# A change to a kernel

A Trainium2 kernel in raw Bass. Each change is traced through the code before it is run; then its result is given, and at the end why.

## The inputs

From the reference program:

~~~python
D_MODEL = 1024
BATCH = 1
SEQ = 1024
DEPTH = 1
DEC_BATCH = 8
DEC_SEQ = 8
PAST_LEN = 256
PAGE_SIZE = 128
POOL_WIDTH = D_MODEL // 4
SGU_WIDTH = D_MODEL // 4
ATT_WIDTH = D_MODEL // 2
MIX_WIDTH = POOL_WIDTH + SGU_WIDTH + ATT_WIDTH
POOL_WINDOWS = (2, 4, 8, 16)
POOL_GROUPS = len(POOL_WINDOWS)
POOL_GROUP_DIM = POOL_WIDTH // POOL_GROUPS
POOL_WMAX = max(POOL_WINDOWS)
POOL_BUF = POOL_WMAX - 1
SGU_GROUPS = 4
SGU_GROUP_DIM = SGU_WIDTH // SGU_GROUPS
SGU_CHUNK = 128
N_HEADS = 8
HEAD_DIM = ATT_WIDTH // N_HEADS
N_KV = 2
REP = N_HEADS // N_KV
N_BRANCH = 3
CMP_BLOCK = 32
CMP_HIDDEN = 2 * HEAD_DIM
SEL_BLOCK = 64
CMP_PER_SEL = SEL_BLOCK // CMP_BLOCK
N_SEL = 16
WINDOW = 512
Q_BLOCK = 128
FORCED_SCORE = 1e4
IN_WIDTH = POOL_WIDTH + 2 * SGU_WIDTH + ATT_WIDTH + N_BRANCH * 2 * N_KV * HEAD_DIM + N_HEADS * N_BRANCH
N_BUCKETS = 32
REL_MAX_DIST = 128
N_EXPERTS = 16
N_GROUPS = 4
EXPERTS_PER_GROUP = N_EXPERTS // N_GROUPS
TOP_K = 2
D_EXPERT = 512
LN_EPS = 1e-5
~~~

The reference program's inputs, by name, type and shape:

~~~text
x_prompt: float32 [1, 1024, 1024]
x_sample: float32 [8, 8, 1024]
cache_cmp_kv: float32 [1, 20, 128, 2, 2, 64]
cache_sel_kv: float32 [1, 20, 128, 2, 2, 64]
state_win_kv: float32 [1, 8, 256, 2, 2, 64]
state_pool: float32 [1, 8, 15, 256]
page_table: int32 [8, 2]
c_prompt: float32 [1, 1024]
c_sample: float32 [8, 1024]
w_in: float32 [1, 1024, 2072]
w_out: float32 [1, 1024, 1024]
pool_w: float32 [1, 4, 64, 64]
pool_scale: float32 [1, 256]
sgu_ln_g: float32 [1, 256]
sgu_ln_b: float32 [1, 256]
sgu_w: float32 [1, 4, 128, 128]
sgu_b: float32 [1, 4, 128]
cmp_pe: float32 [1, 2, 32, 64]
cmp_w1: float32 [1, 2, 2048, 128]
cmp_w2: float32 [1, 2, 128, 64]
rel_bias: float32 [32, 8]
w_mod: float32 [1, 1024, 6144]
b_mod: float32 [1, 6144]
ln_g: float32 [1, 2, 1024]
ln_b: float32 [1, 2, 1024]
router_w: float32 [1024, 16]
router_b: float32 [16]
moe_w_gate: float32 [1, 16, 1024, 512]
moe_w_up: float32 [1, 16, 1024, 512]
moe_w_down: float32 [1, 16, 512, 1024]
~~~

## The kernel

This version passes the check below. Parts that the changes do not touch are left out, as marked.

~~~python
import math
from contextlib import ExitStack
import numpy as np
import concourse.bass as bass
from concourse import mybir
F32, F32R, BF16, I32 = mybir.dt.float32, mybir.dt.float32r, mybir.dt.bfloat16, mybir.dt.int32
ALU, ACT, AX = mybir.AluOpType, mybir.ActivationFunctionType, mybir.AxisListType
P = 128
D = 1024
KT = D // P
SEQ, NB, JS = 1024, 8, 8
NS = NB * JS
NP_TILES = SEQ // P
NT = NP_TILES + 1
# ... lines 15 to 136 left out
    c.w_hi, c.w_lo01 = allocate(c, 0, ("w_hi", 4 * PART, F32R), ("w_lo01", 2 * PART, F32R))
# ... lines 138 to 150 left out
    c.sem = lambda name: ctx.enter_context(nc.semaphore(name))
# ... lines 152 to 254 left out
def mod_vector(c, dve, v):
# ... lines 256 to 261 left out
    if v == 4:
# ... lines 263 to 265 left out
        shift, scale, offset = c.modb[:, 3, :], c.ln1_g, c.ln1_b
# ... lines 267 to 269 left out
        ins = dve.tensor_tensor(m, m, scale, ALU.mult)
# ... lines 271 to 314 left out
def block_projection(c):
    nc, t, sem = c.nc, c.t, c.early_sem
    smp = NP_TILES
# ... lines 318 to 355 left out
    with nc.Block() as block:
        @block.sync
        def _(sp):
            w_src = t["w_in"][0].rearrange("(k p) n -> p k n", p=P)
            def load_x(i):
# ... lines 361 to 363 left out
                src = t["x_prompt"][0, i * P:(i + 1) * P, :] if i < smp else t["x_sample"].rearrange("b j d -> (b j) d")
# ... lines 365 to 434 left out
        def _(pool):
            def store_a(i):
                T, s = tile_rows(i), i % 2
                pool.wait_ge(z_act, i + 1)
                for name, br, at in (("cmp", 0, 0), ("sel", 1, 2 * P)):
                    if i < smp:
# ... lines 441 to 445 left out
            def store_b(i):
# ... lines 447 to 449 left out
                if i < smp:
# ... lines 451 to 454 left out
                if 4 <= i < smp:
# ... lines 456 to 459 left out
                if i == smp:
# ... lines 461 to 479 left out
            pool.dma_start(t["o_sgu_s"][0].rearrange("b j w -> (b j) w"), c.vn[smp % 2][0:NS, :]).then_inc(sgv_out, 16)
# ... lines 481 to 495 left out
        def _(pe):
# ... lines 497 to 568 left out
            def gating(i):
# ... lines 570 to 575 left out
                w = c.sgu_wT if i < smp else c.sgu_wS
# ... lines 577 to 652 left out
            for n in range(N_GROUPS_T):
                group(n)
                if n == 0:
                    gating(smp)
# ... lines 657 to 668 left out
        def _(act):
# ... lines 670 to 686 left out
            def h_part(i):
# ... lines 688 to 692 left out
                if i < smp:
                    for k in range(4):
                        a = act.activation(h[:, k, :], c.bank(2 * (i % 2))[:, k * P:(k + 1) * P], ACT.Identity,
                                           bias=c.modT[:, k, 0:1], scale=c.modT[:, KT + k, 0:1])
# ... lines 697 to 755 left out
            for n in range(N_GROUPS_T):
                if n >= 2:
                    for j, w in enumerate(CUTS):
# ... lines 759 to 763 left out
                        else:
                            act.activation(c.qT[:, n - 4, toks], piece_bank(pc)[:, 0:w], ACT.Identity, scale=SCALE)\
# ... lines 766 to 778 left out
        def _(dve):
# ... lines 780 to 788 left out
            def h_values(i):
# ... lines 790 to 793 left out
                if i < smp:
# ... lines 795 to 799 left out
                for half in range(2):
# ... lines 801 to 803 left out
                    scale, shift = (c.modT[:, KT * v + 4 * half:KT * v + 4 * half + 4, 1:9].unsqueeze(3).to_broadcast([P, 4, NB, JS])
                                    for v in (1, 0))
                    linked(dve.tensor_tensor(dst, src, scale, ALU.mult))
# ... lines 807 to 814 left out
            def keys_out(n):
# ... lines 816 to 818 left out
                dst = c.k_first[:, st, :] if i == 0 else c.k_raw[:, st, i * P:i * P + T] if i < smp else c.k_sample[:, st, :]
                dve.tensor_copy(dst, c.bank(6)[:, 0:T]).then_inc(kT_evac, 1)
            def gated(i):
# ... lines 822 to 824 left out
                if i < smp:
# ... lines 826 to 830 left out
            def normed(i):
                n = 2 * NT + i
                T = tile_rows(i)
                z, vn = stage_bank(n)[0:T, 0:PW], c.vn[i % 2][0:T, :]
                dve.wait_ge(z_ready, n + 1)
                linked(dve.bn_stats(stats[0:T, :], z))
                linked(dve.bn_aggr(mv[0:T, :], stats[0:T, :]))
                dve.tensor_scalar(mv[0:T, 1:2], mv[0:T, 1:2], EPS, None, ALU.add).then_inc(st_ready, 1)
                dve.wait_ge(sqrt_done, i + 1)
                linked(dve.reciprocal(rstd[0:T, :], rstd[0:T, :]))
                if i >= 2:
                    dve.wait_ge(sg_ready, i - 1)
                dve.tensor_scalar(vn, z, mv[0:T, 0:1], rstd[0:T, :], ALU.subtract, ALU.mult).then_inc(z_dve, 1)
                dve.wait_ge(z_dve, i + 1)
                if i == 0:
                    dve.wait_ge(small_in, 16 * 11)
                linked(dve.tensor_tensor(vn, vn, c.lnv_g[0:T, :], ALU.mult))
                dve.tensor_tensor(vn, vn, c.lnv_b[0:T, :], ALU.add).then_inc(vn_ready, 1)
# ... lines 849 to 932 left out
            for i in range(NT):
                normed(i)
# ... lines 935 to 944 left out
            for n in range(N_GROUPS_T):
                if n == 0:
                    mod_vector(c, dve, 5)
                    gated(smp)
# ... lines 949 to 1074 left out
def block_prompt_attention(c):
    nc, t, sem = c.nc, c.t, c.sem
# ... lines 1077 to 1115 left out
        sem(n) for n in ("ps_ps", "ps_ev", "pexp_ev", "pt_ps", "pr_dve", "pr_act", "pv_ps", "po_ev", "cs_ev", "ce_ev",
                         "cn_ev", "cf_ev", "cf_wide", "window_set", "p_link", "pc_zero"))
# ... lines 1118 to 1161 left out
    for n in range(N + 4):
# ... lines 1163 to 1174 left out
        if is_last_pair(n - 3):
            turn_number(("scale", prompt_at(n - 3) // 4), True)
# ... lines 1177 to 1196 left out
    with nc.Block() as block:
# ... lines 1198 to 1224 left out
        def _(pe):
# ... lines 1226 to 1338 left out
            def sample_out():
# ... lines 1340 to 1368 left out
            def scale_turn(b):
                what = ("scale", b)
# ... lines 1371 to 1376 left out
            for n in range(N + 4):
# ... lines 1378 to 1402 left out
                if n == out_step:
                    sample_out()
# ... lines 1405 to 1409 left out
        def _(pool):
# ... lines 1411 to 1419 left out
            for b in range(2 * NP_TILES):
                pool.wait_ge(cf_ev, b + 1)
                if b >= 2:
                    pool.wait_ge(t_ps, number["scale", b - 2] + 1)
                pool.tensor_copy(cf_wide[b % 2], cf[b % 2].unsqueeze(2).to_broadcast([P, NH, HD])).then_inc(wide, 1)
        @block.scalar
        def _(act):
            def exponentials(n):
# ... lines 1428 to 1436 left out
                for g in range(2):
                    act.wait_ge(s_ev, 2 * (first_piece[n + 1] - 1) + g + 1)
                    x = pb[n % 3][:, g, 0:w]
                    act.activation(x, x, ACT.Exp, bias=mx[:, at + g:at + g + 1], scale=-1.0, accum_out=sums[g]).then_inc(e_ev, 1)
# ... lines 1441 to 1478 left out
            for n in range(N + 5):
# ... lines 1480 to 1485 left out
                if is_last_pair(n - 4):
                    b = prompt_at(n - 4) // 4
                    what = ("scale", b)
# ... lines 1489 to 1508 left out
        def _(dve):
# ... lines 1510 to 1559 left out
            def branch_result(b):
                i, br = TILE_ORDER[b // 2], b % 2
                dve.wait_ge(r_act, act_upto[number["scale", b] + 1])
# ... lines 1563 to 1635 left out
            def sample_out():
# ... lines 1637 to 1665 left out
            for n in range(N + 5):
# ... lines 1667 to 1695 left out
                if n == out_step:
                    sample_out()
# ... lines 1698 to 1709 left out
def block_output(c):
    nc, t, sem = c.nc, c.t, c.sem
# ... lines 1712 to 1732 left out
        sem(n) for n in ("oo_ps", "oo_ev", "o_mean", "o_var", "x1_ready", "h2_ready", "ot_ps", "ot_ev", "r_ps", "r_ev", "o_link"))
    wo_hi, wo_lo, mix_hi, mix_lo, squared, eps_set = (sem(n) for n in ("wo_hi", "wo_lo", "mix_hi", "mix_lo", "o_squared", "o_eps"))
    p_ev, s_ps, pick_set = sem("o_parts"), sem("o_sums"), sem("o_pick")
    smp = NP_TILES
    tiles = (smp,) + tuple(range(smp))
    with nc.Block() as block:
        @block.sync
        def _(sp):
# ... lines 1741 to 1743 left out
            def load_x(s):
                i = tiles[s]
                T = tile_rows(i)
                src = t["x_prompt"][0, i * P:(i + 1) * P, :] if i < smp else t["x_sample"].rearrange("b j d -> (b j) d")
# ... lines 1748 to 1770 left out
        def _(pe):
            def project(s, first):
                i = tiles[s]
                if first == 0:
# ... lines 1775 to 1778 left out
                    if i < smp:
                        pe.wait_ge(mix_lo, i + 1)
                for k in range(first, first + 4):
                    if i == 0:
                        pe.wait_ge(wo_lo, k + 1)
                    for n in range(2):
                        if i == smp:
# ... lines 1786 to 1832 left out
        def _(act):
# ... lines 1834 to 1851 left out
            def variance(s):
                T = tile_rows(tiles[s])
                act.wait_ge(mean_ready, s + 1)
                act.activation(squares[0:T, :], t0[0:T, :], ACT.Square, bias=less32[0:T, :], scale=1.0 / 32,
# ... lines 1856 to 1864 left out
            for s in range(NT + 2):
# ... lines 1866 to 1871 left out
                if 2 <= s + 1 < smp:
# ... lines 1873 to 1875 left out
        def _(dve):
# ... lines 1877 to 1887 left out
            def residual(s):
                i = tiles[s]
                T = tile_rows(i)
                if i == smp:
                    dve.wait_ge(vec2_in, 48)
                if s == 1:
                    dve.wait_ge(g1_in, 16)
                dve.wait_ge(o_ps, s + 1)
                b = (s % 2) * 1024
                if i < smp:
                    dve.tensor_tensor(t0[0:T, :], c.psum[0:T, b:b + D], g1[0:T, :], ALU.mult).then_inc(o_ev, 1)
                else:
                    dve.tensor_tensor(t0[0:T, 0:512], c.psum[0:T, b:b + 512], g1s[0:T, 0:512], ALU.mult)
                    dve.tensor_tensor(t0[0:T, 512:], c.psum[NS:P, b:b + 512], g1s[0:T, 512:], ALU.mult).then_inc(o_ev, 1)
                dve.wait_ge(o_ev, s + 1)
                dve.wait_ge(c.x1_in[s], 16)
                linked(dve.scalar_tensor_tensor(out=t0[0:T, :], in0=x1[s % 2][0:T, :], scalar=ALPHA, in1=t0[0:T, :],
                                                op0=ALU.mult, op1=ALU.add, accum_out=total[0:T, :]))
                dve.tensor_scalar(less32[0:T, :], total[0:T, :], -1.0 / (32 * D), None, ALU.mult).then_inc(mean_ready, 1)
                linked(dve.tensor_scalar(less[0:T, :], total[0:T, :], -1.0 / D, None, ALU.mult))
            def normed(s):
                i = tiles[s]
                T = tile_rows(i)
                if s == 1:
                    dve.wait_ge(vec_in, 32)
                dve.wait_ge(var_ready, s + 1)
                linked(dve.reciprocal(rstd[0:T, :], var[0:T, :]))
                if s >= 2:
                    dve.wait_ge(h2_out, 16 * (s - 1))
                    dve.wait_ge(t_ps, s - 1)
                out = t2[s % 2][0:T, :]
                linked(dve.scalar_tensor_tensor(out=out, in0=t0[0:T, :], scalar=less[0:T, :],
                                                in1=(scale2 if i < smp else scale2s)[0:T, :], op0=ALU.add, op1=ALU.mult))
                dve.scalar_tensor_tensor(out=out, in0=out, scalar=rstd[0:T, :], in1=(shift2 if i < smp else shift2s)[0:T, :],
                                         op0=ALU.mult, op1=ALU.add).then_inc(h2_ready, 1)
                if s == 0:
                    dve.wait_ge(ln_in, 32)
                out = x1[s % 2][0:T, :]
                linked(dve.scalar_tensor_tensor(out=out, in0=t0[0:T, :], scalar=less[0:T, :], in1=lng[0:T, :],
                                                op0=ALU.add, op1=ALU.mult))
                dve.scalar_tensor_tensor(out=out, in0=out, scalar=rstd[0:T, :], in1=lnb[0:T, :],
                                         op0=ALU.mult, op1=ALU.add).then_inc(x1_ready, 1)
# ... lines 1930 to 1943 left out
            for s in range(NT + 2):
                if s < NT:
                    residual(s)
                if s >= 2:
                    logits(s - 2)
                if s < NT:
                    normed(s)
                if 2 <= s + 1 < smp:
                    low_parts(s + 1)
            dve.wait_ge(r_ev, NT)
def block_routing(c):
    nc, t, sem = c.nc, c.t, c.sem
# ... lines 1956 to 1965 left out
    strict, before, place_n, tile_at, row = new(P), new(NE, NE), new(P), new(NT), new(1)
# ... lines 1967 to 1994 left out
        sem(n) for n in ("sig_ready", "cnt_ready", "cnt_ps", "before_ps", "dest_ready", "ids_ps", "tab_ready", "r_link",
                         "picked", "chosen", "place_set", "first_ps", "first_id", "consts_in"))
    c.hi_done = [sem(f"hi_done{p}") for p in range(3)]
    c.a_ps, c.down_done = sem("a_ps"), sem("down8_done")
    c.id_set, c.fetches, c.xb_in = sem("id_set"), sem("fetches"), sem("xb_in")
    with nc.Block() as block:
# ... lines 2001 to 2127 left out
        def _(pe):
# ... lines 2129 to 2153 left out
            mm.then_inc(c.down_done, 1)
# ... lines 2155 to 2171 left out
def block_experts(c):
    nc, t, sem = c.nc, c.t, c.sem
# ... lines 2174 to 2178 left out
        sem(n) for n in ("x8_ps", "x8_hi", "x8_lo", "gate8_done", "up8_done", "silu8", "a_ready",
                         "a_hi", "a_lo", "y_act", "y_second", "y_out"))
    a_ps, down_done = c.a_ps, c.down_done
# ... lines 2182 to 2186 left out
    used = (gate_done, up_done, down_done)
# ... lines 2188 to 2213 left out
    with nc.Block() as block:
# ... lines 2215 to 2236 left out
                fetch(s)
            pool.wait_ge(xb_in, slots(pool) * 16 + 16)
        @block.tensor
        def _(pe):
            def turn_x(s):
                pe.wait_ge(xb_in, s * 16 + 16)
                for k in range(KT):
                    mm = pe.transpose(c.bank(4 + k // 4)[:, (k % 4) * P:(k % 4 + 1) * P], xb[:, k * P:(k + 1) * P], c.ident)
                mm.then_inc(x_ps, 1)
            def short_products(out, left, at, nk, step):
                low, skip = (c.w_lo01, 0) if step == DE else (c.w_lo2, 2 * PART)
                steps = [(k, l, w, o) for k in range(nk) for l, w, o in ((0, c.w_hi, 0), (0, low, skip), (1, c.w_hi, 0))]
                for n, (k, l, w, o) in enumerate(steps):
                    mm = pe.matmul(out, left[l][:, k * P:(k + 1) * P], w[:, bass.ds(at - o + k * step, 512)],
                                   start=n == 0, stop=n == len(steps) - 1)
                return mm
            def product(p, e):
                pe.wait_ge(c.lo_done[p], e * 2 + 2)
                short_products(c.bank(p), xT, place(p, 0), KT, DE).then_inc(used[p], 1)
            def turn_a(n):
                pe.wait_ge(a_ready, n + 2)
                for f in range(4):
                    mm = pe.transpose(c.bank(6)[:, f * P:(f + 1) * P], a[:, f * P:(f + 1) * P], c.ident)
                mm.then_inc(a_ps, 1)
            def down(n, e):
                pe.wait_ge(a_lo, n + 3)
                pe.wait_ge(c.lo_done[2], e * 2 + 2)
                pe.wait_ge(y_act, n + 1)
                pe.wait_ge(y_second, n + 1)
                at = e % 2 * PART + place(2, 0)
                for m in range(2):
                    mm = short_products(c.bank(2 + m), aT, at + 512 * m, 4, D)
                mm.then_inc(down_done, 1)
            turn_x(0)
            zero = pe.value_load(c.slot_e[0:1, 0:1], min_val=0, max_val=NE - 1)
            pe.wait_ge(x_lo, 1)
            product(0, zero)
            product(1, zero)
            turn_x(1)
            with pe.Fori(1, slots(pe)) as s:
                e = pe.value_load(c.slot_e[0:1, bass.ds(s, 1)], min_val=0, max_val=NE - 1)
                e_last = pe.value_load(c.slot_e[0:1, bass.ds(s - 1, 1)], min_val=0, max_val=NE - 1)
                pe.wait_ge(x_lo, s + 1)
                pe.wait_ge(sil, s)
                product(0, e)
                turn_a(s - 1)
                product(1, e)
                turn_x(s + 1)
                down(s - 1, e_last)
            n = slots(pe)
            turn_a(n - 1)
            down(n - 1, pe.value_load(c.slot_e[0:1, bass.ds(n - 1, 1)], min_val=0, max_val=NE - 1))
        @block.scalar
        def _(act):
            def split(p, e, odd, begun):
                if p < 2:
                    act.wait_ge(used[p], begun)
                for h in range(2):
                    act.wait_ge(c.raw_in[p][h], e * 16 + 16)
                    o, at = PART * p + h * PART // 2, place(p, odd) + h * PART // 2
                    act.copy(c.w_hi[:, at:at + PART // 2], c.raw[:, o:o + PART // 2]).then_inc(hi_done[p], 1)
            def x_part(s):
                act.wait_ge(x_ps, s + 1)
                for h in range(2):
                    ins = act.copy(xT[0][:, 512 * h:512 * h + 512], c.bank(4 + h))
                ins.then_inc(x_hi, 1)
            def aT_part(s):
                act.wait_ge(a_ps, s + 1)
                act.wait_ge(a_hi, s + 1)
                act.copy(aT[0], c.bank(6)).then_inc(a_hi, 1)
            def y_part(s):
                act.wait_ge(y_act, s + 1)
                act.wait_ge(y_second, s + 1)
                act.dma_start(c.y_d[bass.ds(s * MB, MB), :], y).then_inc(y_out, 16)
            def gate_rows(s):
                act.wait_ge(y_out, s * 16 + 16)
                act.activation(y, c.gate_row, ACT.Identity, scale=is_prompt[:, bass.ds(s, 1)],
                               bias=is_sample[:, bass.ds(s, 1)]).then_inc(gated, 1)
            def slot(s, among):
                act.wait_ge(gate_done, s + 1)
# ... lines 2317 to 2329 stand in the diff
                x_part(0)
                act.wait_ge(g2_in, 16)
                act.wait_ge(kinds_set, 1)
                for h in range(2):
                    act.wait_ge(c.raw_in[2][h], 16)
                    at = PART * 2 + h * PART // 2
                    act.copy(c.w_hi[:, at:at + PART // 2], c.raw[:, at:at + PART // 2]).then_inc(hi_done[2], 1)
            expert_loop(act, first, slot, split)
            n = slots(act)
            aT_part(n)
            gate_rows(n)
            y_part(n)
            act.wait_ge(y_out, n * 16 + 32)
            act.sem_inc(fetches, 1)
        @block.vector
        def _(dve):
            def split(p, e, odd, begun, halves=range(2)):
                for h in halves:
                    dve.wait_ge(hi_done[p], e * 2 + 1 + h)
                    o, at = PART * p + h * PART // 2, place(p, odd) + h * PART // 2
                    low = c.w_lo01[:, at:at + PART // 2] if p < 2 else c.w_lo2[:, at - 2 * PART:at - 2 * PART + PART // 2]
                    dve.tensor_tensor(low, c.raw[:, o:o + PART // 2],
                                      c.w_hi[:, at:at + PART // 2].bitcast(F32), ALU.subtract).then_inc(c.lo_done[p], 1)
            def x_part(s):
                dve.wait_ge(x_hi, s + 1)
                for h in range(2):
                    cols = slice(512 * h, 512 * h + 512)
                    ins = dve.tensor_tensor(xT[1][:, cols], c.bank(4 + h), xT[0][:, cols].bitcast(F32), ALU.subtract)
                ins.then_inc(x_lo, 1)
            def aT_part(s):
                dve.wait_ge(a_hi, s + 2)
                dve.wait_ge(a_lo, s + 1)
                dve.tensor_tensor(aT[1], c.bank(6), aT[0].bitcast(F32), ALU.subtract).then_inc(a_lo, 1)
            def y_part(s):
                dve.wait_ge(down_done, s + 1)
                dve.wait_ge(gated, s + 1)
                dve.tensor_tensor(y[:, 0:512], c.bank(2), y[:, 0:512], ALU.mult).then_inc(y_act, 1)
                dve.tensor_tensor(y[:, 512:], c.bank(3), y[:, 512:], ALU.mult).then_inc(y_second, 1)
            def first():
                split(0, 0, 0, None, (1,))
                x_part(0)
                dve.memset(is_prompt[:, 0:1], 1.0)
                dve.memset(is_sample[:, 0:1], 0.0)
                dve.tensor_scalar(is_prompt[:, 1:], c.ids_i[:, 0:MAX_SLOTS], float(SEQ), None, ALU.is_lt)
                dve.tensor_scalar(is_sample[:, 1:], c.ids_i[:, 0:MAX_SLOTS], float(SEQ), None, ALU.is_ge).then_inc(kinds_set, 1)
                split(1, 0, 0, None)
                split(2, 0, 0, None)
            def slot(s, among):
                aT_part(s)
                among(0)
                dve.wait_ge(sil, s + 1)
                dve.wait_ge(up_done, s + 1)
                dve.tensor_tensor(a, c.bank(1), sg, ALU.mult).then_inc(a_ready, 1)
                x_part(s + 1)
                among(1)
                y_part(s)
                among(2)
            dve.sem_inc(a_ready, 1)
            dve.sem_inc(a_lo, 1)
            expert_loop(dve, first, slot, split)
            aT_part(slots(dve))
            y_part(slots(dve))
def block_combine(c):
    nc, t, sem = c.nc, c.t, c.sem
    RY = NT
    def part(n, count=1):
        return c.combine[:, D * n:D * (n + count)]
    yy = [[part(2 * s + k) for k in range(2)] for s in range(RY)]
    acc = [part(2 * RY + s) for s in range(2)]
    NN = 6
    nrm = [part(2 * RY + 2 + s) for s in range(NN)]
    g2s = part(2 * RY + 2 + NN)
    x1 = c.raw[:, 0:NT * D].rearrange("p (i d) -> p i d", i=NT)
    lng2, lnb2 = (c.raw[:, D * (NT + n):D * (NT + n + 1)] for n in range(2))
    o = (2 * RY + 3 + NN) * D
    squares = part(2 * RY + 3 + NN)
    o += D
# ... lines 2407 to 2413 stand in the diff
    b_done, d_done, y_sum, sum_ready, less_done, squared, var_ready, eps_set, link, half_sum = (
        sem(n) for n in ("b9_done", "d9_done", "y9_sum", "m9_ready", "less9_done", "s9_squared", "v9_ready", "e9_set", "l9", "h9_sum"))
    smp = NP_TILES
    ON_DVE = 2
    with nc.Block() as block:
        @block.tensor
        def _(pe):
            for i in range(ON_DVE, NT):
                T = tile_rows(i)
                pe.wait_ge(d_done, i + 1 - ON_DVE)
                pe.wait_ge(y_in[i % RY], 32 * (i // RY + 1))
                if i >= 4 + ON_DVE:
                    pe.wait_ge(sum_ready, i - 3)
                for n in range(2):
                    for k in range(2):
                        mm = pe.matmul(c.bank(2 * (i % 4) + n)[0:T, :], diag[0:T, i, k, 0:T],
                                       yy[i % RY][k][0:T, 512 * n:512 * n + 512], start=(k == 0), stop=(k == 1))
                mm.then_inc(y_sum, 1)
        @block.gpsimd
        def _(pool):
            def fetch(i):
                T = tile_rows(i)
                for k in range(2):
                    pool.indirect_dma_start(yy[i % RY][k][0:T, :], None, c.y_d,
                                            bass.IndirectOffsetOnAxis(ap=c.dest_y[0:T, i, k:k + 1], axis=0)).then_inc(y_in[i % RY], 16)
            for i in range(RY):
                fetch(i)
            for i in range(smp):
                pool.wait_ge(scaled, i + 1)
                pool.dma_start(t["o_y_p"][0, i * P:(i + 1) * P, :], nrm[i % NN],
                               accum_op=ALU.add).then_inc(done[i] if i < reused else once_out, 16)
        @block.scalar
        def _(act):
            act.wait_ge(shares, 1)
            for i in range(ON_DVE, NT):
                T = tile_rows(i)
                for k in range(2):
                    a = act.activation(diag[0:T, i, k, :], c.ident[0:T, :], ACT.Identity, scale=c.xw[0:T, i, k:k + 1])
                a.then_inc(d_done, 1)
            act.wait_ge(y_in[1], 32)
            act.activation(yy[1][0], yy[1][0], ACT.Identity, scale=c.xw[:, 1, 0:1]).then_inc(half_sum, 1)
            act.wait_ge(eps_set, 1)
            def scale(i):
                act.wait_ge(n_ready, i + 1)
                act.activation(nrm[i % NN], nrm[i % NN], ACT.Identity, scale=st[:, 24 * (i % 2) + 16:24 * (i % 2) + 17]).then_inc(scaled, 1)
# ... lines 2459 to 2464 stand in the diff
                act.wait_ge(less_done, 2 * i + 1)
                act.activation(squares[0:T, :], acc[i % 2][0:T, :], ACT.Square, bias=q[:, 8:9], scale=1.0 / 32,
# ... lines 2467 to 2474 stand in the diff
            def linked(ins):
                links[0] += 1
                ins.then_inc(link, 1)
                dve.wait_ge(link, links[0])
            def residual(i):
                T = tile_rows(i)
                ac = acc[i % 2][0:T, :]
                if i < ON_DVE:
                    dve.wait_ge(y_in[i], 32)
                    first = yy[i][0][0:T, :]
                    if i == 0:
                        linked(dve.tensor_scalar(first, first, c.xw[0:T, i, 0:1], None, ALU.mult))
                    else:
                        dve.wait_ge(half_sum, 1)
                    linked(dve.scalar_tensor_tensor(out=ac, in0=yy[i][1][0:T, :], scalar=c.xw[0:T, i, 1:2], in1=first,
                                                    op0=ALU.mult, op1=ALU.add))
                    total = ac
                else:
                    dve.wait_ge(y_sum, i + 1 - ON_DVE)
                    total = c.psum[0:T, D * (i % 4):D * (i % 4) + D]
                if i == smp:
                    linked(dve.tensor_tensor(ac, total, g2s[0:T, :], ALU.mult))
                    total = ac
                dve.wait_ge(c.x1_in[i], 32)
                q = st[0:T, 24 * (i % 2):24 * (i % 2) + 24]
                dve.scalar_tensor_tensor(out=ac, in0=x1[0:T, i, :], scalar=ALPHA, in1=total, op0=ALU.mult, op1=ALU.add,
                                         accum_out=q[:, 0:1]).then_inc(sum_ready, 1)
            def normed(i):
                T = tile_rows(i)
                q = st[0:T, 24 * (i % 2):24 * (i % 2) + 24]
                out = nrm[i % NN][0:T, :]
                if i >= NN:
                    dve.wait_ge(done[i - NN], 16)
                dve.wait_ge(less_done, 2 * i + 2)
                linked(dve.scalar_tensor_tensor(out=out, in0=acc[i % 2][0:T, :], scalar=q[:, 4:5], in1=lng2[0:T, :],
                                                op0=ALU.add, op1=ALU.mult))
                dve.wait_ge(var_ready, i + 1)
                if i < smp:
                    if i >= 2:
                        dve.wait_ge(scaled, i - 1)
# ... lines 2515 to 2543 stand in the diff
INPUTS = ("x_prompt", "x_sample", "cache_cmp_kv", "cache_sel_kv", "state_win_kv", "state_pool", "page_table",
          "c_prompt", "c_sample", "w_in", "w_out", "pool_w", "pool_scale", "sgu_ln_g", "sgu_ln_b", "sgu_w", "sgu_b",
          "cmp_pe", "cmp_w1", "cmp_w2", "rel_bias", "w_mod", "b_mod", "ln_g", "ln_b", "router_w", "router_b",
          "moe_w_gate", "moe_w_up", "moe_w_down")
OUTPUTS = (("o_y_p", (1, SEQ, D)), ("o_y_s", (NB, JS, D)),
           ("o_cmp_p", (1, 1, SEQ, 2, NKV, HD)), ("o_cmp_s", (1, NB, JS, 2, NKV, HD)),
           ("o_sel_p", (1, 1, SEQ, 2, NKV, HD)), ("o_sel_s", (1, NB, JS, 2, NKV, HD)),
           ("o_win_p", (1, 1, 512, 2, NKV, HD)), ("o_win_s", (1, NB, PAST, 2, NKV, HD)),
           ("o_pool_p", (1, 1, PBUF, PW)), ("o_pool_s", (1, NB, PBUF, PW)), ("o_sgu_s", (1, NB, JS, PW)))
def build_program(nc, t):
    with ExitStack() as ctx:
        c = setup(nc, ctx, t)
        for part in BLOCKS:
            part(c)
        while c.stacks:
            c.stacks.pop().close()
def kernel(**inputs):
    import concourse.bacc as bacc
    from concourse.bass_utils import run_bass_kernel_spmd
    nc = bacc.Bacc("TRN2", target_bir_lowering=False, num_devices=1)
    arrays, t = {}, {}
    made = constants()
    for name in INPUTS + CONST_INPUTS:
        a = np.ascontiguousarray(made[name] if name in made else inputs[name])
        arrays[f"in_{name}"] = a
        t[name] = nc.dram_tensor(f"in_{name}", a.shape, mybir.dt.from_np(a.dtype), kind="ExternalInput").ap()
    for name, shape in OUTPUTS:
        t[name] = nc.dram_tensor(f"out_{name}", shape, F32, kind="ExternalOutput").ap()
    build_program(nc, t)
    r = run_bass_kernel_spmd(nc, [arrays], core_ids=[0])
    return tuple(r.results[0][f"out_{name}"] for name, _ in OUTPUTS)
~~~

## The check

Each version is built for the chip and then run in the instruction-level simulator with its race detector on. The run must end, and the outputs must be finite and agree with the reference within bounds. A version can fail by a data race, a semaphore race, a deadlock, NaN or inf, wrong values, a read of memory that it has not written, or a refusal by the build. The simulator fills memory that was never written with NaN and refuses most reads of bytes that still belong to an earlier tile.

## Change 1, to the kernel above

~~~diff
--- before.py
+++ after.py
@@ -2317,13 +2317,13 @@
                 act.wait_ge(a_ready, s + 1)
                 act.activation(sg, c.bank(0), ACT.Silu).then_inc(sil, 1)
                 aT_part(s)
-                gate_rows(s)
                 among(0)
                 act.wait_ge(up_done, s + 1)
                 x_part(s + 1)
+                gate_rows(s)
                 among(1)
+                among(2)
                 y_part(s)
-                among(2)
             act.sem_inc(y_out, 16)
             act.sem_inc(a_hi, 1)
             def first():
@@ -2407,7 +2407,7 @@
     st, eps, both = c.combine[:, o:o + 48], c.combine[:, o + 48:o + 49], c.combine[:, o + 49:o + 49 + NT]
     shares = sem("y9_shares")
     diag = c.combine[:, o + 64:o + 64 + NT * 2 * P].rearrange("p (i k q) -> p i k q", i=NT, k=2)
-    n_ready, scaled, sample_out, once_out = sem("n9_ready"), sem("n9_scaled"), sem("y9_sample"), sem("y9_once")
+    n_ready, scaled, sample_out, half_out, once_out = sem("n9_ready"), sem("n9_scaled"), sem("y9_sample"), sem("y9_half"), sem("y9_once")
     y_in = [sem(f"y9_in{s}") for s in range(RY)]
     reused = NT - NN
     done = [sem(f"y9_out{s}") for s in range(reused)]
@@ -2459,6 +2459,8 @@
             for i in range(NT):
                 T = tile_rows(i)
                 q = st[0:T, 24 * (i % 2):24 * (i % 2) + 24]
+                if i == smp:
+                    scale(i - 1)
                 act.wait_ge(sum_ready, i + 1)
                 act.activation(q[:, 8:9], q[:, 0:1], ACT.Identity, scale=-1.0 / (32 * D)).then_inc(less_done, 1)
                 act.activation(q[:, 4:5], q[:, 0:1], ACT.Identity, scale=-1.0 / D).then_inc(less_done, 1)
@@ -2467,8 +2469,10 @@
                                accum_out=q[:, 12:13]).then_inc(squared, 1)
                 act.wait_ge(squared, i + 1)
                 act.activation(q[:, 12:13], q[:, 12:13], ACT.Sqrt, bias=eps[0:T, :]).then_inc(var_ready, 1)
-                if i >= 1:
+                if 1 <= i < smp:
                     scale(i - 1)
+            act.wait_ge(b_done, 1)
+            act.dma_start(t["o_y_s"].rearrange("b j d -> (b j) d")[:, 0:512], nrm[smp % NN][0:NS, 0:512]).then_inc(half_out, 16)
         @block.vector
         def _(dve):
             links = [0]
@@ -2515,29 +2519,34 @@
                     dve.reciprocal(q[:, 16:17], q[:, 12:13]).then_inc(n_ready, 1)
                     return
                 linked(dve.reciprocal(q[:, 16:17], q[:, 12:13]))
-                dve.scalar_tensor_tensor(out=out, in0=out, scalar=q[:, 16:17], in1=lnb2[0:T, :],
-                                         op0=ALU.mult, op1=ALU.add).then_inc(b_done, 1)
+                for n in range(2):
+                    dve.scalar_tensor_tensor(out=out[:, 512 * n:512 * n + 512], in0=out[:, 512 * n:512 * n + 512],
+                                             scalar=q[:, 16:17], in1=lnb2[0:T, 512 * n:512 * n + 512],
+                                             op0=ALU.mult, op1=ALU.add).then_inc(b_done, 1)
             dve.memset(eps, EPS).then_inc(eps_set, 1)
             linked(dve.tensor_tensor(both, c.xw[:, :, 0], c.xw[:, :, 1], ALU.add))
             linked(dve.reciprocal(both, both))
             dve.tensor_tensor(c.xw, c.xw, both.unsqueeze(2).to_broadcast([P, NT, 2]), ALU.mult).then_inc(shares, 1)
             dve.wait_ge(shares, 1)
             dve.wait_ge(c.v_in, 48)
-            for i in range(NT):
+            for i in range(smp):
                 residual(i)
                 if i >= 1:
                     normed(i - 1)
+            normed(smp - 1)
+            residual(smp)
             normed(smp)
         @block.sync
         def _(sp):
             sp.dma_start(g2s[0:NS, :], sample_rows(c, 5)).then_inc(c.v_in, 16)
-            sp.wait_ge(b_done, 1)
-            sp.dma_start(t["o_y_s"].rearrange("b j d -> (b j) d"), nrm[smp % NN][0:NS, :]).then_inc(sample_out, 16)
+            sp.wait_ge(b_done, 2)
+            sp.dma_start(t["o_y_s"].rearrange("b j d -> (b j) d")[:, 512:], nrm[smp % NN][0:NS, 512:]).then_inc(sample_out, 16)
             sp.wait_ge(c.out_done, c.out_total)
             for s in range(reused):
                 sp.wait_ge(done[s], 16)
             sp.wait_ge(once_out, 16 * (smp - reused))
             sp.wait_ge(sample_out, 16)
+            sp.wait_ge(half_out, 16)
 BLOCKS = (block_projection, retire_early_semaphores, memory_attention, block_prompt_attention, memory_output, block_output, memory_routing, block_routing,
           memory_experts, block_experts, memory_combine, block_combine)
 CONST_INPUTS = ("ident", "onehot", "cph1", "share", "cph2", "cph3", "cph4")
~~~

### Trace

1. The diff in order.
 - Hunk 1 (`block_experts`, scalar `slot`): `gate_rows(s)` moves from before `among(0)` to after `x_part(s + 1)`, and `among(2)` moves from after `y_part(s)` to before it. It touches `y`, `gated`, `y_out`, `c.w_hi` part 2 and `hi_done[2]`.
 - Hunk 2 (`block_combine`): a new semaphore `half_out`.
 - Hunk 3 (scalar): `scale(i - 1)` goes to the head of the trip when `i == smp`. It touches `n_ready`, `scaled`, `nrm` and `st`.
 - Hunk 4 (scalar): the tail scale is limited to `1 <= i < smp`. A DMA of the left 512 columns of `nrm[smp % NN]` follows `b_done` 1.
 - Hunk 5 (vector): the last sample write is split into two halves, each incrementing `b_done`, and `normed(smp - 1)` now precedes `residual(smp)`.
 - Hunk 5 (sync): waits `b_done` 2, stores the right half, and waits `half_out`.

2. `gate_rows` moved. It waits `y_out >= s*16+16`. `act.sem_inc(y_out, 16)` gives the first 16 and each `y_part` DMA another, so slot s waits for the store of slot s-1. That store is issued at the end of the previous trip, so writing `y` stays safe. The consumer is DVE `y_part(s)`, with `dve.wait_ge(gated, s + 1)`. Can the later position close a cycle?
 - ACT must first pass `up_done >= s+1` and `x_ps >= s+2`.
 - PE in trip s runs `product(0, e)`, `turn_a(s - 1)`, `product(1, e)`, `turn_x(s + 1)`, then `down(s - 1)`. Only the last waits for `y_act`, with `n+1 = s`, which DVE `y_part(s-1)` supplies.
 - DVE `y_part(s)` follows `among(1)`, which needs ACT's `among(1)`; ACT reaches that without DVE's `y_part(s)`.

 There is no cycle.

3. `among(2)` moved: progress. For p = 2, ACT `split` waits only `c.raw_in[2][h] >= e*16+16`. The loader is left out, but the raw buffer can be freed by `lo_done[2]` of the previous expert, which DVE made in an earlier trip. On the printed lines, no increment it needs comes from ACT's own later `y_part(s)`. DVE's `among(2)` follows its `y_part(s)`, which needs `gated` (already issued) and `down_done`. No deadlock is visible.

4. `among(2)` moved: what did its old place protect? The write is `act.copy(c.w_hi[:, at:at + PART // 2], ...)` with `at = place(p, odd) + ...`. `w_hi` has 4 parts. The reader is `down(n, e)`, with `at = e % 2 * PART + place(2, 0)`, so part 2 is double buffered by expert parity. The protection in `split` is `if p < 2: act.wait_ge(used[p], begun)`; for p = 2 there is no wait on `used[2]`, which is `down_done`.
 Before the change, ACT ran `y_part(s)` first. That waits `y_act >= s+1`; DVE increments `y_act` after `dve.wait_ge(down_done, s + 1)`. One increment of `down_done` comes from the routing block, so s+1 means `down(s-1)` has finished. After the change this chain comes after the split.

5. Does `down(s-1)` read the same half of the double buffer? Parts 0 and 1 have a single buffer, so the split for the next expert belongs to the last slot of the current one; `expert_loop` itself is left out.
 - Expert e with two slots, s-1 and s: `down(s-1, e)` reads parity e and the split writes parity e+1. These are disjoint.
 - Expert e with one slot s, and e-1 in slot s-1: `down(s-1, e-1)` reads parity e-1, and ACT writes expert e+1, of the same parity. These are the same bytes. For example, with e=3, s=5: PE in trip 5 reads expert 2's half for `down(4, 2)` while ACT writes expert 4's high parts into it.

 Is the one-slot case met? 1088 tokens at `TOP_K` 2 give 2176 rows over 16 experts, 136 on average. If a slot has 128 rows (as the 128-row `xb` transposes suggest), ordinary scatter about that mean leaves some inner expert at or below one slot.

6. Does some other wait still order ACT after `down(s-1)`? ACT's waits in trip s before the split are:
 - `gate_done` s+1 and `up_done` s+1: products issued by PE before `down(s-1)`.
 - `a_ready` s+1: DVE in trip s-1.
 - `a_ps` s+1: `turn_a(s-1)`, before `down`.
 - `x_ps` s+2: `turn_x(s + 1)`, immediately before `down(s-1)` on PE.
 - `y_out` s*16+16: the store of trip s-1, which covers `down(s-2)` only.
 - `used[1]` in `among(1)`: `up_done` again.
 - `raw_in[2]`: filled after the previous raw data were consumed. DVE made expert e's low parts in trip s-1 after `y_part(s-1)`, again covering only `down(s-2)`.

 None covers `down(s-1)`. The Trainium skill's architecture overview says that engines run in parallel and synchronize only through semaphores, so PE program order gives ACT nothing here. PE's own `lo_done[2]` wait is for the older expert and does not hold ACT. The suspicion stands: ACT's write to `w_hi` part 2 is unordered with PE's read. DVE's low half is still protected, because its `among(2)` follows its `y_part(s)`.

7. Combine order. DVE now runs residual(0), residual(1), normed(0), ..., residual(7), normed(6), normed(7), residual(8), normed(8).
 - ACT trip 7 ends with `scale(6)`. Trip 8 begins with `scale(7)`, waiting `n_ready` 8 from `normed(7)`, then `sum_ready` 9 from `residual(8)`. DVE produces them in that order.
 - `normed(7)` needs `scaled` 6, which is `scale(5)` in ACT trip 6. It also needs `var_ready` 8 from ACT trip 7, before any wait on `n_ready` 8. There is no cycle.
 - PE's last trip needs `sum_ready` 5.

8. Reuse in `residual(8)`: it writes `acc[0]` and `q` of parity 0. ACT's reads for tile 6 ended before `var_ready` 7 and `less_done` 14, both waited for in `normed(6)`. `normed(8)` writes `q[:, 16:17]` after `var_ready` 9, which ACT reaches after `scale(6)`. `nrm[2]` is freed by `done[2]`, and `reused` is 3. This closes.

9. Split sample store. Both halves read `q[:, 16:17]` after a `linked` reciprocal, and write disjoint columns. `b_done` 1 can only be the first half, since VectorE is strict FIFO per the Trainium skill's TensorE page. ACT stores columns 0:512 and sync stores 512: after `b_done` 2, to disjoint DRAM columns. A DMA from ACT is legal, and `half_out` is awaited at 16. The live semaphore total cannot be formed from the printed lines.

10. Weighing. The combine hunks close. The expert hunk removes the only printed ordering between `down(s-1)` and ACT's refill of the same-parity `w_hi` half, and it bites whenever an inner expert has exactly one slot. The overlap may be short in time, but nothing orders the pair. Wrong values would be the same fault seen later. The forecast is a data race on `c.w_hi`; the remaining doubt is the unseen `expert_loop` and loader.

Verdict before the run: it fails with a data race (chance of passing: 24 in 100).

### Result

The version failed with a data race.

~~~text
RaceCondition: Single-core race (core 0)
WRITE(w_hi) without proper synchronization with prior op READ(w_hi) which is PE instruction #4430, but this WRITE is only synchronized with PE instructions through #4427.
Prior Instruction I-9850 :  PE Matmult out=[dt.float32@psum_set+1024:[[4096, 128], [1, 512]]] in=[dt.float32r@w_hi_set:R[PE_tmp_9842][[16384, 128], [1, 512]], dt.float32r@a_parts_set+512:[[1024, 128], [1, 128]]] start_tensor_calc=False stop_tensor_calc=False tile_size=(128, 128) tile_position=(0, 0) 
Current Instruction I-10395 : ACT TensorCopy wait:S[raw_in2_0]>=R[Activation_tmp_10361] out=[dt.float32r@w_hi_set+8192:[[16384, 128], [1, 2048]]] in=[dt.float32@raw_set+8192:[[12288, 128], [1, 2048]]]  update:S[hi_done2]++1
~~~

## Trying a fix

Steps 4 to 6 found this: the ACT write at `w_hi_set+8192`, counting `hi_done2`, is the part 2 refill; PE #4430 reads `w_hi` in `down`; ACT's synchronization ends at #4427. The refill needs `down_done` at `s + 1`; waiting there keeps `among(2)` before `y_part(s)`.

~~~diff
--- before.py
+++ after.py
@@ -2323,4 +2323,5 @@
                 gate_rows(s)
                 among(1)
+                act.wait_ge(down_done, s + 1)
                 among(2)
                 y_part(s)
~~~

The routing block supplies one `down_done`, so `s + 1` covers the last matmul of `down(s - 1)`. That call needs `a_lo` from `aT_part(s)`, `lo_done[2]` for its own expert, made earlier, and `y_act` and `y_second` from the previous trip, all obtainable before ACT's new wait, so no cycle appears. No semaphore or space is added. The unseen `expert_loop` and the combine hunks, which the first fault may have hidden, leave some doubt, but their printed orderings close. Chance of passing: 88 in 100.

The patched version passed the check.

The pass confirms that waiting on `down_done` before the refill removes the reported pair; the patched version was not run on a chip. It cures the fault. `among(2)` still precedes `y_part(s)`, but its refill can no longer overlap `down(s - 1)`, even where the two use different halves. That `expert_loop` adds no conflicting order was a guess. The combine hunks passed only together with the added wait.

## Why change 1 failed

The rule, from the Trainium skill's architecture overview, is that engines are ordered only by semaphores; PE's program order after `turn_x(s + 1)` gives ACT nothing. Before the change, ACT's `y_part(s)` stood ahead of the split, and its waits on `y_act` and `y_second` implied DVE's `dve.wait_ge(down_done, s + 1)`. A chip could overwrite weights mid-read too (not run).

The trace in hindsight. The cause was the reported one. Step 6 decided it: it listed ACT's waits in trip s and found that the store wait reaches only `down(s-2)`. Its list left out `a_hi` in `aT_part` and the `raw_in` waits of parts 0 and 1; the message shows that these do not order the pair either. Step 4 had found what the old position protected. Recounted, `down_done` s+1 does mean `down(s-1)`, because routing adds one.

Step 5 guessed at row counts per slot and at the left-out `expert_loop`, and steps 3 and 6 at the left-out loader. The result settles that the overlap is unordered for this input; a one-slot expert is likely the case, but the message does not give s or e. The patched version keeps the combine hunks, so steps 7 to 9 stand in the simulator, and the semaphore total fits the build. Nothing here settles them on a chip. In step 8, the sentence that ACT's reads for tile 6 ended before `var_ready` 7 is too broad: `scale(6)` reads `q[:, 16:17]` later. `residual(8)` does not write that column, so the step's conclusion holds.

To carry over. When a write to a reused buffer moves ahead of another call on the same engine, list which waits in that call, even indirect ones, covered the last reader of the same bytes, and test the case in which those bytes are reused soonest, here a one-slot expert.
